# A change to a kernel

A Trainium2 kernel in Tile for eight cores. Each change is traced through the code before it is run; then its result is given, and at the end why.

## The reference

~~~python
import math
import jax, jax.numpy as jnp
from jax import lax
import numpy as np
D_MODEL = 1024
BATCH = 1
SEQ = 1024
DEPTH = 2
CHUNK = 64
N_A_LAYERS = DEPTH // 2
N_B_LAYERS = DEPTH - N_A_LAYERS
RET_HEADS = 8
RET_QK_DIM = D_MODEL // RET_HEADS
RET_V_DIM = 2 * RET_QK_DIM
RET_QK_WIDTH = RET_HEADS * RET_QK_DIM
RET_WIDTH = RET_HEADS * RET_V_DIM
RET_IN_WIDTH = 2 * RET_QK_WIDTH + 2 * RET_WIDTH
DIFF_HEADS = 8
DIFF_HEAD_DIM = D_MODEL // (2 * DIFF_HEADS)
DIFF_V_DIM = 2 * DIFF_HEAD_DIM
DIFF_QK_WIDTH = DIFF_HEADS * 2 * DIFF_HEAD_DIM
DIFF_WIDTH = DIFF_HEADS * DIFF_V_DIM
DIFF_IN_WIDTH = DIFF_QK_WIDTH + DIFF_WIDTH
KV_WIDTH = DIFF_QK_WIDTH + DIFF_WIDTH
ROPE_THETA = 10000.0
Q_BLOCK = 128
EPS = 1e-6
kernel_name = "yoco_retention_diffattn_sandwich"
def rmsnorm(x, g):
    xf = x.astype(jnp.float32)
    y = xf * lax.rsqrt(jnp.mean(xf * xf, axis=-1, keepdims=True) + EPS)
    return (y * g.astype(jnp.float32)).astype(x.dtype)
def rope(x):
    s, dim = x.shape[1], x.shape[-1]
    half = dim // 2
    inv = ROPE_THETA ** (-jnp.arange(half, dtype=jnp.float32) / half)
    ang = jnp.arange(s, dtype=jnp.float32)[:, None] * inv[None, :]
    shape = (1, s) + (1,) * (x.ndim - 3) + (half,)
    cos = jnp.cos(ang).reshape(shape)
    sin = jnp.sin(ang).reshape(shape)
    xf = x.astype(jnp.float32)
    x1, x2 = xf[..., :half], xf[..., half:]
    return jnp.concatenate([x1 * cos - x2 * sin, x1 * sin + x2 * cos], axis=-1).astype(x.dtype)
def retention(q, k, v):
    b, s, h, dk = q.shape
    dv = v.shape[-1]
    n = s // CHUNK
    log_gamma = jnp.log1p(-jnp.exp2(-5.0 - jnp.arange(h, dtype=jnp.float32)))
    pos = jnp.arange(CHUNK, dtype=jnp.float32)
    diff = pos[:, None] - pos[None, :]
    decay_mask = jnp.where(diff[None] >= 0,
                           jnp.exp(jnp.maximum(diff, 0.0)[None] * log_gamma[:, None, None]),
                           0.0)
    q_decay = jnp.exp((pos[None, :] + 1.0) * log_gamma[:, None])[:, :, None]
    k_decay = jnp.exp((CHUNK - 1.0 - pos[None, :]) * log_gamma[:, None])[:, :, None]
    chunk_decay = jnp.exp(CHUNK * log_gamma)[None, :, None, None]
    def to_chunks(t):
        return t.astype(jnp.float32).reshape(b, n, CHUNK, h, t.shape[-1]).transpose(1, 0, 3, 2, 4)
    qc = to_chunks(q)
    kc = to_chunks(k) * (dk ** -0.5)
    vc = to_chunks(v)
    scores = jnp.einsum('nbhid,nbhjd->nbhij', qc, kc) * decay_mask[None, None]
    intra = jnp.einsum('nbhij,nbhje->nbhie', scores, vc)
    def step(state, inp):
        q_i, k_i, v_i = inp
        inter = jnp.einsum('bhcd,bhde->bhce', q_i * q_decay, state)
        state = state * chunk_decay + jnp.einsum('bhcd,bhce->bhde', k_i * k_decay, v_i)
        return state, inter
    state0 = jnp.zeros((b, h, dk, dv), jnp.float32)
    _, inter = lax.scan(step, state0, (qc, kc, vc))
    o = (intra + inter).transpose(1, 0, 3, 2, 4).reshape(b, s, h, dv)
    mu = jnp.mean(o, axis=-1, keepdims=True)
    var = jnp.mean(jnp.square(o - mu), axis=-1, keepdims=True)
    return (o - mu) * lax.rsqrt(var + EPS)
def diff_attention(q, k, v, lam):
    b, s, h, _, dh = q.shape
    dv = v.shape[-1]
    nblk = s // Q_BLOCK
    scale = dh ** -0.5
    qb = q.reshape(b, nblk, Q_BLOCK, h, 2, dh).transpose(1, 0, 2, 3, 4, 5)
    kf = k.astype(jnp.float32)
    vf = v.astype(jnp.float32)
    key_chunk = jnp.arange(s) // CHUNK
    neg = jnp.finfo(jnp.float32).min
    def block(args):
        q_i, i = args
        q_chunk = (i * Q_BLOCK + jnp.arange(Q_BLOCK)) // CHUNK
        mask = key_chunk[None, :] <= q_chunk[:, None]
        sc = jnp.einsum('bqhtd,bkhtd->bhtqk', q_i.astype(jnp.float32), kf) * scale
        p = jax.nn.softmax(jnp.where(mask, sc, neg), axis=-1)
        w = p[:, :, 0] - lam * p[:, :, 1]
        return jnp.einsum('bhqk,bkhe->bqhe', w, vf)
    out = lax.map(block, (qb, jnp.arange(nblk)))
    return out.transpose(1, 0, 2, 3, 4).reshape(b, s, h, dv)
def setup_float32(seed: int = 0) -> dict:
    key = jax.random.key(0)
    ks = jax.random.split(key, 16)
    f32 = jnp.float32
    def nrm(k, shape, scale):
        return jax.random.normal(k, shape, f32) * scale
    return {
        "x": nrm(ks[0], (BATCH, SEQ, D_MODEL), 1.0),
        "pre_norm": 1.0 + nrm(ks[1], (DEPTH, D_MODEL), 0.02),
        "post_norm": 1.0 + nrm(ks[2], (DEPTH, D_MODEL), 0.02),
        "w_in_a": nrm(ks[3], (N_A_LAYERS, D_MODEL, RET_IN_WIDTH), D_MODEL ** -0.5),
        "w_out_a": nrm(ks[4], (N_A_LAYERS, RET_WIDTH, D_MODEL), RET_WIDTH ** -0.5),
        "kv_norm": 1.0 + nrm(ks[5], (D_MODEL,), 0.02),
        "w_kv": nrm(ks[6], (D_MODEL, KV_WIDTH), D_MODEL ** -0.5),
        "w_in_b": nrm(ks[7], (N_B_LAYERS, D_MODEL, DIFF_IN_WIDTH), D_MODEL ** -0.5),
        "lam_q1": nrm(ks[8], (N_B_LAYERS, DIFF_HEAD_DIM), 0.1),
        "lam_k1": nrm(ks[9], (N_B_LAYERS, DIFF_HEAD_DIM), 0.1),
        "lam_q2": nrm(ks[10], (N_B_LAYERS, DIFF_HEAD_DIM), 0.1),
        "lam_k2": nrm(ks[11], (N_B_LAYERS, DIFF_HEAD_DIM), 0.1),
        "sub_norm_b": 1.0 + nrm(ks[12], (N_B_LAYERS, DIFF_V_DIM), 0.02),
        "w_out_b": nrm(ks[13], (N_B_LAYERS, DIFF_WIDTH, D_MODEL), DIFF_WIDTH ** -0.5),
    }
def reference_float32(x, pre_norm, post_norm, w_in_a, w_out_a, kv_norm, w_kv, w_in_b,
              lam_q1, lam_k1, lam_q2, lam_k2, sub_norm_b, w_out_b):
    b, s, _ = x.shape
    k_shared = None
    v_shared = None
    for layer in range(DEPTH):
        h = rmsnorm(x, pre_norm[layer])
        if layer < N_A_LAYERS:
            proj = h @ w_in_a[layer]
            q = proj[..., :RET_QK_WIDTH].reshape(b, s, RET_HEADS, RET_QK_DIM)
            k = proj[..., RET_QK_WIDTH:2 * RET_QK_WIDTH].reshape(b, s, RET_HEADS, RET_QK_DIM)
            v = proj[..., 2 * RET_QK_WIDTH:2 * RET_QK_WIDTH + RET_WIDTH].reshape(b, s, RET_HEADS, RET_V_DIM)
            gate = proj[..., 2 * RET_QK_WIDTH + RET_WIDTH:]
            o = retention(rope(q), rope(k), v).reshape(b, s, RET_WIDTH)
            y = (o.astype(x.dtype) * jax.nn.silu(gate)) @ w_out_a[layer]
        else:
            j = layer - N_A_LAYERS
            if k_shared is None:
                kv = rmsnorm(x, kv_norm) @ w_kv
                k_shared = rope(kv[..., :DIFF_QK_WIDTH].reshape(b, s, DIFF_HEADS, 2, DIFF_HEAD_DIM))
                v_shared = kv[..., DIFF_QK_WIDTH:].reshape(b, s, DIFF_HEADS, DIFF_V_DIM)
            lambda_init = 0.8 - 0.6 * math.exp(-0.3 * layer)
            lam = (jnp.exp(jnp.sum(lam_q1[j].astype(jnp.float32) * lam_k1[j].astype(jnp.float32)))
                   - jnp.exp(jnp.sum(lam_q2[j].astype(jnp.float32) * lam_k2[j].astype(jnp.float32)))
                   + lambda_init)
            proj = h @ w_in_b[layer - N_A_LAYERS]
            q = rope(proj[..., :DIFF_QK_WIDTH].reshape(b, s, DIFF_HEADS, 2, DIFF_HEAD_DIM))
            gate = proj[..., DIFF_QK_WIDTH:]
            o = diff_attention(q, k_shared, v_shared, lam)
            o = rmsnorm(o, sub_norm_b[j]) * (1.0 - lambda_init)
            o = o.reshape(b, s, DIFF_WIDTH).astype(x.dtype)
            y = (o * jax.nn.silu(gate)) @ w_out_b[j]
        x = x + rmsnorm(y, post_norm[layer])
    return x
_drawn_inputs = setup_float32
def setup_float32(seed=0):
    import zlib
    import numpy as np
    out = dict(_drawn_inputs(seed))
    spreads = {}
    factors = {'kv_norm': 3.019, 'lam_k1': 8.0, 'lam_q2': 8.0, 'sub_norm_b': 5.363}
    for name, (base, spread) in spreads.items():
        noise = np.random.default_rng([zlib.crc32(name.encode()), seed]).standard_normal(out[name].shape)
        drawn = base * np.exp(spread * noise) if base else spread * noise
        out[name] = __import__('jax').numpy.asarray(drawn.astype(out[name].dtype))
    for name, factor in factors.items():
        out[name] = (out[name] * factor).astype(out[name].dtype)
    return out
def setup_inputs():
    return {k: jnp.asarray(v).astype(jnp.bfloat16) for k, v in setup_float32(0).items()}
def reference(**inputs):
    out = reference_float32(**{k: v.astype(jnp.float32) for k, v in inputs.items()})
    return jax.tree.map(lambda v: v.astype(jnp.bfloat16), out)
~~~

## The kernel

This version passes the check below.

~~~python
import math
import numpy as np
import concourse.bass as bass
from concourse import mybir
FP = mybir.dt.float32
BF = mybir.dt.bfloat16
ACT = mybir.ActivationFunctionType
ALU = mybir.AluOpType
AX = mybir.AxisListType
S = 1024
D = 1024
P = 128
NT = 8
EPS = 1e-6
LAMBDA_INIT = 0.8 - 0.6 * math.exp(-0.3)
NEG = -1.0e30
def input_shard_spec():
    return {}
def _tables():
    pos = np.arange(S, dtype=np.float32)
    out = []
    for half in (64, 32):
        inv = (10000.0 ** (-np.arange(half, dtype=np.float32) / half)).astype(np.float32)
        ang = pos[:, None] * inv[None, :]
        cs = np.stack([np.cos(ang), np.sin(ang)], axis=1)
        out.append(np.ascontiguousarray(cs.reshape(NT, P, 2, half).transpose(1, 0, 2, 3)).astype(np.float32))
    h = np.arange(8, dtype=np.float64)
    lg = np.log1p(-np.exp2(-5.0 - h))
    p = np.arange(S, dtype=np.float64) - 512.0
    dq = np.exp(p[None, :] * lg[:, None])
    dk = np.exp(-p[None, :] * lg[:, None]) * (128.0 ** -0.5)
    dec = np.stack([dq, dk], axis=-1).reshape(8, NT, P, 2).transpose(0, 2, 1, 3)
    out.append(np.ascontiguousarray(dec).astype(np.float32))
    return out
def kernel(tc, ins, outs):
    nc = tc.nc
    out = outs[0]
    x = ins["x"][0]
    w_in_a, w_out_a = ins["w_in_a"][0], ins["w_out_a"][0]
    w_kv, w_in_b, w_out_b = ins["w_kv"], ins["w_in_b"][0], ins["w_out_b"][0]
    groups = [list(range(8))]
    V, A, PE, G = nc.vector, nc.scalar, nc.tensor, nc.gpsimd
    csa_np, csb_np, dec_np = _tables()
    csa_d = nc.inline_tensor(csa_np.reshape(P, -1), name="csa_tab")
    csb_d = nc.inline_tensor(csb_np.reshape(P, -1), name="csb_tab")
    dec_d = nc.inline_tensor(dec_np.reshape(8 * P, -1), name="dec_tab")
    pid = nc.partition_id()
    from contextlib import ExitStack
    with ExitStack() as es:
        cp = es.enter_context(tc.sbuf_pool(name="const", bufs=1))
        wp = es.enter_context(tc.sbuf_pool(name="work", bufs=2))
        ps = es.enter_context(tc.psum_pool(name="ps", bufs=1))
        def big():
            return ps.tile([P, 1024], FP, name="big", tag="big", bufs=2)
        def tb():
            return ps.tile([P, 8, P], BF, name="tb", tag="tb", bufs=1)
        def mf(n):
            return ps.tile([P, n], FP, name="mf", tag="m", bufs=2)
        def mb(n):
            return ps.tile([P, n], BF, name="mb", tag="m", bufs=2)
        xt = [cp.tile([P, D], BF, name=f"x{t}") for t in range(NT)]
        wa = [cp.tile([P, 4, 768], BF, name=f"wa{g}") for g in range(2)]
        g0 = cp.tile([P, 8], BF, name="g0")
        nc.sync.dma_start(out=xt[0][:], in_=x[0:P])
        A.dma_start(out=g0[:], in_=ins["pre_norm"][0].rearrange("(k p) -> p k", p=P))
        def load_wa(g):
            rows = w_in_a[g * 512:(g + 1) * 512].rearrange("(k p) c -> p k c", p=P)
            for i, (o, base, n) in enumerate([(0, 0, 128), (128, 1024, 128), (256, 2048, 256), (512, 4096, 256)]):
                (nc.sync, A)[i % 2].dma_start(out=wa[g][:, :, o:o + n], in_=rows[:, :, bass.ds(pid * n + base, n)])
        load_wa(0)
        csa = cp.tile([P, NT, 2, 64], FP, name="csa")
        dec = cp.tile([P, NT, 2], FP, name="dec")
        A.dma_start(out=csa[:].rearrange("p a b c -> p (a b c)"), in_=csa_d[:, :])
        A.dma_start(out=dec[:].rearrange("p a b -> p (a b)"), in_=dec_d[bass.ds(pid * P, P), :])
        nc.sync.dma_start(out=xt[1][:], in_=x[P:2 * P])
        load_wa(1)
        for t in range(2, NT):
            nc.sync.dma_start(out=xt[t][:], in_=x[t * P:(t + 1) * P])
        xo = cp.tile([P, D], BF, name="xo")
        nc.sync.dma_start(out=xo[:], in_=x[bass.ds(pid * P, P), :])
        gp = [cp.tile([P, D], BF, name=f"gp{i}") for i in range(2)]
        nc.sync.dma_start(out=gp[0][:], in_=ins["post_norm"][0:1].to_broadcast([P, D]))
        woa = [cp.tile([P, 4, D], BF, name=f"woa{i}") for i in range(4)]
        for i in range(4):
            nc.sync.dma_start(out=woa[i][:], in_=w_out_a[i * 512:(i + 1) * 512].rearrange("(k p) c -> p k c", p=P))
        wb = cp.tile([P, 8, 512], BF, name="wb")
        for seg, (src, base) in enumerate([(w_in_b, 0), (w_kv, 0), (w_kv, 1024), (w_in_b, 1024)]):
            nc.sync.dma_start(
                out=wb[:, :, seg * P:(seg + 1) * P],
                in_=src.rearrange("(k p) c -> p k c", p=P)[:, :, bass.ds(pid * P + base, P)],
            )
        g1 = cp.tile([P, 8], BF, name="g1")
        gk = cp.tile([P, 8], BF, name="gk")
        nc.sync.dma_start(out=g1[:], in_=ins["pre_norm"][1].rearrange("(k p) -> p k", p=P))
        nc.sync.dma_start(out=gk[:], in_=ins["kv_norm"].rearrange("(k p) -> p k", p=P))
        gsb = cp.tile([P, 1], BF, name="gsb")
        nc.sync.dma_start(out=gsb[:], in_=ins["sub_norm_b"].rearrange("o p -> p o"))
        csb = cp.tile([P, NT, 2, 32], FP, name="csb")
        nc.sync.dma_start(out=csb[:].rearrange("p a b c -> p (a b c)"), in_=csb_d[:, :])
        lamv = cp.tile([P, 4, 64], BF, name="lamv")
        for i, n in enumerate(["lam_q1", "lam_k1", "lam_q2", "lam_k2"]):
            nc.sync.dma_start(out=lamv[:, i, :], in_=ins[n][0:1].to_broadcast([P, 64]))
        nc.sync.dma_start(out=gp[1][:], in_=ins["post_norm"][1:2].to_broadcast([P, D]))
        wob = [cp.tile([P, 4, D], BF, name=f"wob{i}") for i in range(2)]
        for i in range(2):
            nc.sync.dma_start(out=wob[i][:], in_=w_out_b[i * 512:(i + 1) * 512].rearrange("(k p) c -> p k c", p=P))
        ident = cp.tile([P, P], BF, name="ident")
        G.memset(ident[:], 1.0)
        G.affine_select(out=ident[:], in_=ident[:], compare_op=ALU.is_equal, fill=0.0, base=0,
                        pattern=[[-1, P]], channel_multiplier=1)
        cmask = cp.tile([P, P], BF, name="cmask")
        G.memset(cmask[:], 1.0)
        G.affine_select(out=cmask[:], in_=cmask[:], compare_op=ALU.is_ge, fill=0.0, base=0,
                        pattern=[[1, P]], channel_multiplier=-1)
        mhalf = cp.tile([P, 1], FP, name="mhalf")
        G.memset(mhalf[:], -0.5)
        mrow = cp.tile([1, P], BF, name="mrow")
        G.memset(mrow[:, 0:64], NEG)
        G.memset(mrow[:, 64:128], 0.0)
        orow = cp.tile([1, 64], BF, name="orow")
        G.memset(orow[:], 1.0)
        def rsqrt_from(dst, ss, n, tag):
            ms = wp.tile([P, 1], FP, name="ms", tag=tag)
            V.tensor_scalar(ms[:], ss, 1.0 / n, EPS, ALU.mult, ALU.add)
            G.tensor_tensor(dst, ms[:], mhalf[:], ALU.pow)
        was = wa
        g0f = cp.tile([P, 8], FP, name="g0f")
        V.tensor_copy(g0f[:], g0[:])
        for g in range(2):
            for j in range(4):
                k = 4 * g + j
                junk = wp.tile([P, 256], BF, name="junk", tag="junk")
                sm = wp.tile([P, 1], FP, name="sm", tag="sm")
                A.activation(junk[:], wa[g][:, j, 256:512], ACT.Copy, accum_out=sm[:])
                mn = wp.tile([P, 1], FP, name="mn", tag="mn")
                V.tensor_scalar_mul(mn[:], sm[:], 1.0 / 256)
                V.tensor_scalar(was[g][:, j, 256:512], wa[g][:, j, 256:512], mn[:], g0f[:, k:k + 1],
                                ALU.subtract, ALU.mult)
                V.tensor_scalar_mul(was[g][:, j, 0:256], wa[g][:, j, 0:256], g0f[:, k:k + 1])
                V.tensor_scalar_mul(was[g][:, j, 512:768], wa[g][:, j, 512:768], g0f[:, k:k + 1])
        oT = cp.tile([P, 8, 2, P], BF, name="oT")
        oTr = cp.tile([P, 8, 2, P], BF, name="oTr")
        x1T = cp.tile([P, 8, P], BF, name="x1T")
        x1Ta = cp.tile([P, 8, 8, P], BF, name="x1Ta")
        r1 = cp.tile([P, 1], FP, name="r1")
        r1a = cp.tile([P, 8, 1], FP, name="r1a")
        snd2 = cp.tile([P, 8, P], BF, name="snd2")
        rcv2 = cp.tile([P, 8, P], BF, name="rcv2")
        x2 = cp.tile([P, D], BF, name="x2")
        x2a = cp.tile([P, 8, D], BF, name="x2a")
        state = ps.tile([P, 256], FP, name="state", tag="st", bufs=1)
        cc = es.enter_context(tc.collective(
            replica_groups=groups,
            shared_outs=[oTr[:], x1Ta[:], r1a[:], rcv2[:], x2a[:]], sems=8))
        for t in range(NT):
            xT = wp.tile([P, 8, P], BF, name="xT", tag="xT")
            pt = tb()
            for k in range(8):
                PE.transpose(pt[:, k, :], xt[t][:, k * P:(k + 1) * P], ident[:])
            V.tensor_copy(xT[:, 0:4, :], pt[:, 0:4, :])
            A.copy(xT[:, 4:8, :], pt[:, 4:8, :])
            ss = wp.tile([P, 1], FP, name="ssx", tag="ssx")
            sq = wp.tile([P, D], BF, name="sqx", tag="sqx")
            A.activation(sq[:], xt[t][:], ACT.Square, accum_out=ss[:])
            rs = wp.tile([P, 1], FP, name="rsx", tag="rsx")
            rsqrt_from(rs[:], ss[:], D, "msx")
            rd = wp.tile([P, 2], FP, name="rd", tag="rd")
            V.tensor_scalar_mul(rd[:], dec[:, t, :], rs[:])
            pj = big()
            for k in range(8):
                wk = was[k // 4][:, k % 4, :]
                PE.matmul(pj[:, 0:512], xT[:, k, :], wk[:, 0:512], start=(k == 0), stop=(k == 7))
                PE.matmul(pj[:, 512:768], xT[:, k, :], wk[:, 512:768], start=(k == 0), stop=(k == 7))
            t1 = wp.tile([P, 2, 2, 64], FP, name="t1", tag="t1")
            u = wp.tile([P, 2, 2, 64], FP, name="u", tag="u")
            for i in range(2):
                src = pj[:, i * P:(i + 1) * P].rearrange("p (h c) -> p h c", h=2)
                V.scalar_tensor_tensor(t1[:, i], src, rd[:, i:i + 1],
                                       csa[:, t, 0:1, :].to_broadcast([P, 2, 64]), ALU.mult, ALU.mult)
                V.scalar_tensor_tensor(u[:, i], src, rd[:, i:i + 1],
                                       csa[:, t, 1:2, :].to_broadcast([P, 2, 64]), ALU.mult, ALU.mult)
            qk = wp.tile([P, 2, 2, 64], BF, name="qk", tag="qk")
            V.tensor_tensor(qk[:, :, 0, :], t1[:, :, 0, :], u[:, :, 1, :], ALU.subtract)
            V.tensor_tensor(qk[:, :, 1, :], t1[:, :, 1, :], u[:, :, 0, :], ALU.add)
            v = wp.tile([P, 256], BF, name="v", tag="v")
            A.activation(v[:], pj[:, 256:512], ACT.Copy, scale=rs[:])
            sg = wp.tile([P, 256], BF, name="sg", tag="sg")
            A.activation(sg[:], pj[:, 512:768], ACT.Silu, scale=rs[:])
            pq = mb(256)
            for i in range(2):
                PE.transpose(pq[:, i * P:(i + 1) * P], qk[:, i].rearrange("p h c -> p (h c)"), ident[:])
            qkT = wp.tile([P, 2, P], BF, name="qkT", tag="qkT")
            V.tensor_copy(qkT[:].rearrange("p a b -> p (a b)"), pq[:])
            psc = mf(P)
            PE.matmul(psc[:], qkT[:, 1, :], qkT[:, 0, :], start=True, stop=True)
            sT = wp.tile([P, P], BF, name="sT", tag="sT")
            V.tensor_tensor(sT[:], psc[:], cmask[:], ALU.mult)
            po = mf(256)
            if t > 0:
                PE.matmul(po[:], qkT[:, 0, :], st_bf[:], start=True, stop=False)
            PE.matmul(po[:], sT[:], v[:], start=(t == 0), stop=True)
            if t < NT - 1:
                PE.matmul(state[:], qk[:, 1].rearrange("p h c -> p (h c)"), v[:], start=(t == 0), stop=True,
                          skip_group_check=True)
                st_bf = wp.tile([P, 256], BF, name="st_bf", tag="st_bf")
                A.copy(st_bf[:], state[:])
            so = wp.tile([P, 1], FP, name="so", tag="so")
            sqo = wp.tile([P, 256], BF, name="sqo", tag="sqo")
            A.activation(sqo[:], po[:], ACT.Square, accum_out=so[:])
            ro = wp.tile([P, 1], FP, name="ro", tag="ro")
            rsqrt_from(ro[:], so[:], 256, "mso")
            og = wp.tile([P, 256], BF, name="og", tag="og")
            V.scalar_tensor_tensor(og[:], po[:], ro[:], sg[:], ALU.mult, ALU.mult)
            pot = mb(256)
            for i in range(2):
                PE.transpose(pot[:, i * P:(i + 1) * P], og[:, i * P:(i + 1) * P], ident[:])
            V.tensor_copy(oT[:, t].rearrange("p a b -> p (a b)"), pot[:])
        g1f = cp.tile([P, 8], FP, name="g1f")
        V.tensor_copy(g1f[:], g1[:])
        gkf = cp.tile([P, 8], FP, name="gkf")
        V.tensor_copy(gkf[:], gk[:])
        g1q = cp.tile([P, 8], FP, name="g1q")
        V.tensor_scalar_mul(g1q[:], g1[:], 0.125)
        for k in range(8):
            G.tensor_scalar_mul(wb[:, k, 0:128], wb[:, k, 0:128], g1q[:, k:k + 1])
            G.tensor_scalar_mul(wb[:, k, 128:384], wb[:, k, 128:384], gkf[:, k:k + 1])
            G.tensor_scalar_mul(wb[:, k, 384:512], wb[:, k, 384:512], g1f[:, k:k + 1])
        gsf = cp.tile([P, 1], FP, name="gsf")
        V.tensor_scalar_mul(gsf[:], gsb[:], 1.0 - LAMBDA_INIT)
        cc.remote_dma_broadcast_einops(
            oTr[:].rearrange("p r h c -> p r (h c)"), oT[:].rearrange("p s h c -> p s (h c)"),
            remote_sem=cc.sems[0], rearrange="R p S f -> S p R f")
        cc.wait_inc(cc.sems[0], 16, acquire=[oTr[:]])
        def out_proj(lhs, rhs, nk, gpost, resid, dst):
            y = big()
            ss2 = wp.tile([P, 2], FP, name="ss2", tag="ss2")
            gy = wp.tile([P, D], FP, name="gy", tag="gy", bufs=1)
            for h in range(2):
                sl = slice(h * 512, (h + 1) * 512)
                for k in range(nk):
                    PE.matmul(y[:, sl], lhs(k), rhs(k)[:, sl], start=(k == 0), stop=(k == nk - 1))
                sq = wp.tile([P, 512], BF, name="sqy", tag="sqy")
                A.activation(sq[:], y[:, sl], ACT.Square, accum_out=ss2[:, h:h + 1])
                V.tensor_tensor(gy[:, sl], y[:, sl], gpost[:, sl], ALU.mult)
            ssum = wp.tile([P, 1], FP, name="ssum", tag="ssum")
            V.tensor_add(ssum[:], ss2[:, 0:1], ss2[:, 1:2])
            ry = wp.tile([P, 1], FP, name="ry", tag="ry")
            rsqrt_from(ry[:], ssum[:], D, "msy")
            for h in range(2):
                sl = slice(h * 512, (h + 1) * 512)
                V.scalar_tensor_tensor(dst[:, sl], gy[:, sl], ry[:], resid[:, sl], ALU.mult, ALU.add)
            return gy, ry
        x1b = cp.tile([P, D], BF, name="x1b")
        gy1, ry1 = out_proj(lambda k: oTr[:, k // 2, k % 2, :], lambda k: woa[k // 4][:, k % 4, :], 16,
                            gp[0], xo, x1b)
        x1f = cp.tile([P, D], FP, name="x1f")
        pt = tb()
        for j in range(4):
            for k in (2 * j, 2 * j + 1):
                PE.transpose(pt[:, k, :], x1b[:, k * P:(k + 1) * P], ident[:])
            if j % 2 == 0:
                V.tensor_copy(x1T[:, 2 * j:2 * j + 2, :], pt[:, 2 * j:2 * j + 2, :])
            else:
                A.copy(x1T[:, 2 * j:2 * j + 2, :], pt[:, 2 * j:2 * j + 2, :])
            cc.remote_dma_broadcast_einops(
                x1Ta[:, :, 2 * j:2 * j + 2, :].rearrange("p r k c -> p r (k c)"),
                x1T[:, 2 * j:2 * j + 2, :].rearrange("p k c -> p (k c)"),
                remote_sem=cc.sems[1 + j], repeat="R p f -> S p R f")
        ss1 = wp.tile([P, 1], FP, name="ss1", tag="ss1")
        sq1 = wp.tile([P, D], BF, name="sq1", tag="sqx")
        A.activation(sq1[:], x1b[:], ACT.Square, accum_out=ss1[:])
        rsqrt_from(r1[:], ss1[:], D, "ms1")
        cc.remote_dma_broadcast_einops(r1a[:], r1[:], remote_sem=cc.sems[5], repeat="R p f -> S p R f")
        for j in range(4):
            cc.wait_inc(cc.sems[1 + j], 16, acquire=[x1Ta[:, :, 2 * j:2 * j + 2, :]])
        cc.wait_inc(cc.sems[5], 16, acquire=[r1a[:]])
        V.scalar_tensor_tensor(x1f[:], gy1[:], ry1[:], xo[:], ALU.mult, ALU.add)
        lp = wp.tile([P, 2], FP, name="lp", tag="lp")
        lj = wp.tile([P, 2, 64], FP, name="lj", tag="lj")
        V.tensor_tensor(lj[:], lamv[:].rearrange("p (a b) c -> p a b c", b=2)[:, :, 0, :],
                        lamv[:].rearrange("p (a b) c -> p a b c", b=2)[:, :, 1, :], ALU.mult)
        V.reduce_sum(lp[:], lj[:], axis=AX.X)
        le = wp.tile([P, 2], FP, name="le", tag="le")
        A.activation(le[:], lp[:], ACT.Exp)
        nlam = cp.tile([P, 1], FP, name="nlam")
        V.tensor_sub(nlam[:], le[:, 1:2], le[:, 0:1])
        V.tensor_scalar_add(nlam[:], nlam[:], -LAMBDA_INIT)
        r1h = cp.tile([P, 8], FP, name="r1h")
        V.tensor_scalar_mul(r1h[:], r1a[:, :, 0], 0.5)
        qT = cp.tile([P, NT, P], BF, name="qT")
        kT = cp.tile([P, NT * P], BF, name="kT")
        vb = cp.tile([P, NT, P], BF, name="vb")
        gs = cp.tile([P, NT, P], BF, name="gs")
        def b_evac(t, pj):
            r = r1a[:, t, :]
            t1 = wp.tile([P, 8, 32], FP, name="t1b", tag="t1")
            u = wp.tile([P, 8, 32], FP, name="ub", tag="u")
            src = pj[:, 0:256].rearrange("p (g c) -> p g c", g=8)
            V.scalar_tensor_tensor(t1[:], src, r, csb[:, t, 0:1, :].to_broadcast([P, 8, 32]), ALU.mult, ALU.mult)
            V.scalar_tensor_tensor(u[:], src, r, csb[:, t, 1:2, :].to_broadcast([P, 8, 32]), ALU.mult, ALU.mult)
            qk = wp.tile([P, 4, 2, 32], BF, name="qkb", tag="qk")
            t1v = t1[:].rearrange("p (g h) c -> p g h c", h=2)
            uv = u[:].rearrange("p (g h) c -> p g h c", h=2)
            V.tensor_tensor(qk[:, :, 0, :], t1v[:, :, 0, :], uv[:, :, 1, :], ALU.subtract)
            V.tensor_tensor(qk[:, :, 1, :], t1v[:, :, 1, :], uv[:, :, 0, :], ALU.add)
            A.activation(vb[:, t, :], pj[:, 256:384], ACT.Copy, scale=r)
            th = wp.tile([P, P], FP, name="th", tag="th")
            A.activation(th[:], pj[:, 384:512], ACT.Tanh, scale=r1h[:, t:t + 1])
            V.scalar_tensor_tensor(gs[:, t, :], th[:], 1.0, pj[:, 384:512], ALU.add, ALU.mult)
            pq = mb(256)
            for i in range(2):
                PE.transpose(pq[:, i * P:(i + 1) * P], qk[:, 2 * i:2 * i + 2].rearrange("p g h c -> p (g h c)"), ident[:])
            V.tensor_copy(qT[:, t, :], pq[:, 0:P])
            A.copy(kT[:, t * P:(t + 1) * P], pq[:, P:2 * P])
        def attn(t):
            n = (t + 1) * P
            e, sm = [], []
            for c in range(2):
                lo, hi = 64 * c, 64 * c + 64
                sc = big()
                for n0 in range(0, n, 512):
                    n1 = min(n, n0 + 512)
                    PE.matmul(sc[:, n0:n1], qT[lo:hi, t, :], kT[lo:hi, n0:n1], start=True, stop=True)
                PE.matmul(sc[:, n - 64:n], mrow[:], orow[:], start=False, stop=True, skip_group_check=True)
                nm = wp.tile([P, 1], FP, name="nm", tag=f"nm{c}")
                V.tensor_reduce(nm[:], sc[:, 0:n], AX.X, ALU.max, negate=True)
                ec = wp.tile([P, S], BF, name="ec", tag=f"e{c}")
                s_ = wp.tile([P, 1], FP, name="s_", tag=f"s{c}")
                A.activation(ec[:, 0:n], sc[:, 0:n], ACT.Exp, bias=nm[:], accum_out=s_[:])
                e.append(ec)
                sm.append(s_)
            rc = wp.tile([P, 2], FP, name="rc", tag="rc")
            V.reciprocal(rc[:, 0:1], sm[0][:])
            V.reciprocal(rc[:, 1:2], sm[1][:])
            ratio = wp.tile([P, 1], FP, name="ratio", tag="ratio")
            V.scalar_tensor_tensor(ratio[:], sm[0][:], nlam[:], rc[:, 1:2], ALU.mult, ALU.mult)
            w = wp.tile([P, S], BF, name="w", tag="w")
            V.scalar_tensor_tensor(w[:, 0:n], e[1][:, 0:n], ratio[:], e[0][:, 0:n], ALU.mult, ALU.add)
            pt = tb()
            for b in range(t + 1):
                PE.transpose(pt[:, b, :], w[:, b * P:(b + 1) * P], ident[:])
            wT = wp.tile([P, 8, P], BF, name="wT", tag="xT")
            hb = (t + 1) // 2
            if hb:
                V.tensor_copy(wT[:, 0:hb, :], pt[:, 0:hb, :])
            A.copy(wT[:, hb:t + 1, :], pt[:, hb:t + 1, :])
            po = mf(P)
            for b in range(t + 1):
                PE.matmul(po[:], wT[:, b, :], vb[:, b, :], start=(b == 0), stop=(b == t))
            so = wp.tile([P, 1], FP, name="sob", tag="so")
            sqo = wp.tile([P, P], BF, name="sqob", tag="sqo")
            A.activation(sqo[:], po[:], ACT.Square, scale=rc[:, 0:1], accum_out=so[:])
            ro = wp.tile([P, 1], FP, name="rob", tag="ro")
            rsqrt_from(ro[:], so[:], P, "mso")
            f1 = wp.tile([P, 1], FP, name="f1", tag="f1")
            V.scalar_tensor_tensor(f1[:], ro[:], rc[:, 0:1], r1h[:, t:t + 1], ALU.mult, ALU.mult)
            og = wp.tile([P, P], BF, name="ogb", tag="og")
            V.scalar_tensor_tensor(og[:], po[:], f1[:], gs[:, t, :], ALU.mult, ALU.mult)
            pot = mb(P)
            PE.transpose(pot[:], og[:], ident[:])
            V.tensor_scalar_mul(snd2[:, t, :], pot[:], gsf[:])
        pjs = [big() for _ in range(2)]
        for k in range(8):
            for t in range(4):
                PE.matmul(pjs[t // 2][:, (t % 2) * 512:(t % 2 + 1) * 512], x1Ta[:, t, k, :], wb[:, k, :],
                          start=(k == 0), stop=(k == 7))
        for t in range(4):
            b_evac(t, pjs[t // 2][:, (t % 2) * 512:(t % 2 + 1) * 512])
        for t in range(4, 8):
            pj = ps.tile([P, 512], FP, name="pjb", tag="st", bufs=1)
            for k in range(8):
                PE.matmul(pj[:], x1Ta[:, t, k, :], wb[:, k, :], start=(k == 0), stop=(k == 7))
            b_evac(t, pj[:])
            attn(t - 4)
        for t in range(4, 8):
            attn(t)
        cc.remote_dma_broadcast_einops(rcv2[:], snd2[:], remote_sem=cc.sems[6], rearrange="R p S f -> S p R f")
        cc.wait_inc(cc.sems[6], 16, acquire=[rcv2[:]])
        out_proj(lambda k: rcv2[:, k, :], lambda k: wob[k // 4][:, k % 4, :], 8, gp[1], x1f, x2)
        cc.remote_dma_broadcast_einops(x2a[:], x2[:], remote_sem=cc.sems[7], repeat="R p f -> S p R f")
        cc.wait_inc(cc.sems[7], 16, acquire=[x2a[:]])
        ov = out[0].rearrange("(r p) f -> p r f", r=8)
        nc.sync.dma_start(out=ov[:, 0:4], in_=x2a[:, 0:4])
        A.dma_start(out=ov[:, 4:8], in_=x2a[:, 4:8])
~~~

## The check

Each version is built for the chip and then run in the instruction-level simulator with its race detector on. The run must end, and the outputs must be finite and agree with the reference within bounds. A version can fail by a data race, a semaphore race, a deadlock, NaN or inf, wrong values, a read of memory that it has not written, or a refusal by the build. The simulator fills memory that was never written with NaN and refuses most reads of bytes that still belong to an earlier tile. Tile gives a tile its slot at its first write; tiles of one tag take their slots in the order in which the code first writes them, while other ready work may be reordered; a deadlock over slots is found when the kernel is built. The race detector takes semaphore waits and drains, with what follows from them, as order. Queue order serves between TensorE's matmuls and transposes, except in the row-tile case below; on another engine it does not order a compute instruction's write after an earlier compute instruction's read, whatever the distance. It also counts as data races, when nothing orders them, two engines on one PSUM bank and 32-partition quadrant, reads included; two matmuls from different row tiles of one tiling mode into one bank and quadrant; and two Pool instructions in which different Q7 cores both read or both write the same 16 partitions, the cores being counted from each operand's start partition. A wait on an engine's compute instruction covers its earlier compute instructions. Most reads of SBUF or PSUM bytes last written under another tensor's name are refused, padding included.

## Change 1, to the kernel above

~~~diff
--- before.py
+++ after.py
@@ -50,14 +50,12 @@
         cp = es.enter_context(tc.sbuf_pool(name="const", bufs=1))
         wp = es.enter_context(tc.sbuf_pool(name="work", bufs=2))
         ps = es.enter_context(tc.psum_pool(name="ps", bufs=1))
-        def big():
-            return ps.tile([P, 1024], FP, name="big", tag="big", bufs=2)
-        def tb():
-            return ps.tile([P, 8, P], BF, name="tb", tag="tb", bufs=1)
-        def mf(n):
-            return ps.tile([P, n], FP, name="mf", tag="m", bufs=2)
-        def mb(n):
-            return ps.tile([P, n], BF, name="mb", tag="m", bufs=2)
+        def s1():
+            return ps.tile([P, 512], FP, name="s1", tag="s1", bufs=2)
+        def s2(n=512, dt=FP):
+            return ps.tile([P, n], dt, name="s2", tag="s2", bufs=3)
+        def mt(n, dt):
+            return ps.tile([P, n], dt, name="mt", tag="m", bufs=2)
         xt = [cp.tile([P, D], BF, name=f"x{t}") for t in range(NT)]
         wa = [cp.tile([P, 4, 768], BF, name=f"wa{g}") for g in range(2)]
         g0 = cp.tile([P, 8], BF, name="g0")
@@ -65,15 +63,15 @@
         A.dma_start(out=g0[:], in_=ins["pre_norm"][0].rearrange("(k p) -> p k", p=P))
         def load_wa(g):
             rows = w_in_a[g * 512:(g + 1) * 512].rearrange("(k p) c -> p k c", p=P)
-            for i, (o, base, n) in enumerate([(0, 0, 128), (128, 1024, 128), (256, 2048, 256), (512, 4096, 256)]):
-                (nc.sync, A)[i % 2].dma_start(out=wa[g][:, :, o:o + n], in_=rows[:, :, bass.ds(pid * n + base, n)])
+            for i, (o, base, n) in enumerate([(0, 0, 128), (512, 2048, 256), (128, 1024, 128), (256, 4096, 256)]):
+                nc.sync.dma_start(out=wa[g][:, :, o:o + n], in_=rows[:, :, bass.ds(pid * n + base, n)])
         load_wa(0)
         csa = cp.tile([P, NT, 2, 64], FP, name="csa")
         dec = cp.tile([P, NT, 2], FP, name="dec")
-        A.dma_start(out=csa[:].rearrange("p a b c -> p (a b c)"), in_=csa_d[:, :])
-        A.dma_start(out=dec[:].rearrange("p a b -> p (a b)"), in_=dec_d[bass.ds(pid * P, P), :])
         nc.sync.dma_start(out=xt[1][:], in_=x[P:2 * P])
         load_wa(1)
+        nc.sync.dma_start(out=dec[:].rearrange("p a b -> p (a b)"), in_=dec_d[bass.ds(pid * P, P), :])
+        nc.sync.dma_start(out=csa[:].rearrange("p a b c -> p (a b c)"), in_=csa_d[:, :])
         for t in range(2, NT):
             nc.sync.dma_start(out=xt[t][:], in_=x[t * P:(t + 1) * P])
         xo = cp.tile([P, D], BF, name="xo")
@@ -114,16 +112,19 @@
                         pattern=[[1, P]], channel_multiplier=-1)
         mhalf = cp.tile([P, 1], FP, name="mhalf")
         G.memset(mhalf[:], -0.5)
-        mrow = cp.tile([1, P], BF, name="mrow")
-        G.memset(mrow[:, 0:64], NEG)
-        G.memset(mrow[:, 64:128], 0.0)
-        orow = cp.tile([1, 64], BF, name="orow")
-        G.memset(orow[:], 1.0)
+        ones = cp.tile([P, P], BF, name="ones")
+        G.memset(ones[:], 1.0)
+        mq = cp.tile([P, P], BF, name="mq")
+        mk = cp.tile([P, P], BF, name="mk")
+        G.memset(mq[:], 0.0)
+        G.memset(mk[:], 0.0)
+        for r in (0, 64):
+            G.memset(mq[r:r + 1, 0:64], NEG)
+            G.memset(mk[r:r + 1, 64:128], NEG)
         def rsqrt_from(dst, ss, n, tag):
             ms = wp.tile([P, 1], FP, name="ms", tag=tag)
             V.tensor_scalar(ms[:], ss, 1.0 / n, EPS, ALU.mult, ALU.add)
             G.tensor_tensor(dst, ms[:], mhalf[:], ALU.pow)
-        was = wa
         g0f = cp.tile([P, 8], FP, name="g0f")
         V.tensor_copy(g0f[:], g0[:])
         for g in range(2):
@@ -131,13 +132,12 @@
                 k = 4 * g + j
                 junk = wp.tile([P, 256], BF, name="junk", tag="junk")
                 sm = wp.tile([P, 1], FP, name="sm", tag="sm")
-                A.activation(junk[:], wa[g][:, j, 256:512], ACT.Copy, accum_out=sm[:])
+                A.activation(junk[:], wa[g][:, j, 512:768], ACT.Copy, accum_out=sm[:])
                 mn = wp.tile([P, 1], FP, name="mn", tag="mn")
                 V.tensor_scalar_mul(mn[:], sm[:], 1.0 / 256)
-                V.tensor_scalar(was[g][:, j, 256:512], wa[g][:, j, 256:512], mn[:], g0f[:, k:k + 1],
+                V.tensor_scalar_mul(wa[g][:, j, 0:512], wa[g][:, j, 0:512], g0f[:, k:k + 1])
+                V.tensor_scalar(wa[g][:, j, 512:768], wa[g][:, j, 512:768], mn[:], g0f[:, k:k + 1],
                                 ALU.subtract, ALU.mult)
-                V.tensor_scalar_mul(was[g][:, j, 0:256], wa[g][:, j, 0:256], g0f[:, k:k + 1])
-                V.tensor_scalar_mul(was[g][:, j, 512:768], wa[g][:, j, 512:768], g0f[:, k:k + 1])
         oT = cp.tile([P, 8, 2, P], BF, name="oT")
         oTr = cp.tile([P, 8, 2, P], BF, name="oTr")
         x1T = cp.tile([P, 8, P], BF, name="x1T")
@@ -148,13 +148,13 @@
         rcv2 = cp.tile([P, 8, P], BF, name="rcv2")
         x2 = cp.tile([P, D], BF, name="x2")
         x2a = cp.tile([P, 8, D], BF, name="x2a")
-        state = ps.tile([P, 256], FP, name="state", tag="st", bufs=1)
+        state = ps.tile([P, 256], FP, name="state", tag="pj", bufs=1)
         cc = es.enter_context(tc.collective(
             replica_groups=groups,
             shared_outs=[oTr[:], x1Ta[:], r1a[:], rcv2[:], x2a[:]], sems=8))
         for t in range(NT):
             xT = wp.tile([P, 8, P], BF, name="xT", tag="xT")
-            pt = tb()
+            pt = s2(1024, BF).rearrange("p (k c) -> p k c", k=8)
             for k in range(8):
                 PE.transpose(pt[:, k, :], xt[t][:, k * P:(k + 1) * P], ident[:])
             V.tensor_copy(xT[:, 0:4, :], pt[:, 0:4, :])
@@ -166,11 +166,12 @@
             rsqrt_from(rs[:], ss[:], D, "msx")
             rd = wp.tile([P, 2], FP, name="rd", tag="rd")
             V.tensor_scalar_mul(rd[:], dec[:, t, :], rs[:])
-            pj = big()
+            pj = s1()
+            pv = s2(256)
             for k in range(8):
-                wk = was[k // 4][:, k % 4, :]
-                PE.matmul(pj[:, 0:512], xT[:, k, :], wk[:, 0:512], start=(k == 0), stop=(k == 7))
-                PE.matmul(pj[:, 512:768], xT[:, k, :], wk[:, 512:768], start=(k == 0), stop=(k == 7))
+                wk = wa[k // 4][:, k % 4, :]
+                PE.matmul(pj[:], xT[:, k, :], wk[:, 0:512], start=(k == 0), stop=(k == 7))
+                PE.matmul(pv[:], xT[:, k, :], wk[:, 512:768], start=(k == 0), stop=(k == 7))
             t1 = wp.tile([P, 2, 2, 64], FP, name="t1", tag="t1")
             u = wp.tile([P, 2, 2, 64], FP, name="u", tag="u")
             for i in range(2):
@@ -180,22 +181,22 @@
                 V.scalar_tensor_tensor(u[:, i], src, rd[:, i:i + 1],
                                        csa[:, t, 1:2, :].to_broadcast([P, 2, 64]), ALU.mult, ALU.mult)
             qk = wp.tile([P, 2, 2, 64], BF, name="qk", tag="qk")
-            V.tensor_tensor(qk[:, :, 0, :], t1[:, :, 0, :], u[:, :, 1, :], ALU.subtract)
-            V.tensor_tensor(qk[:, :, 1, :], t1[:, :, 1, :], u[:, :, 0, :], ALU.add)
+            G.tensor_tensor(qk[:, :, 0, :], t1[:, :, 0, :], u[:, :, 1, :], ALU.subtract)
+            G.tensor_tensor(qk[:, :, 1, :], t1[:, :, 1, :], u[:, :, 0, :], ALU.add)
             v = wp.tile([P, 256], BF, name="v", tag="v")
-            A.activation(v[:], pj[:, 256:512], ACT.Copy, scale=rs[:])
+            A.activation(v[:], pv[:], ACT.Copy, scale=rs[:])
             sg = wp.tile([P, 256], BF, name="sg", tag="sg")
-            A.activation(sg[:], pj[:, 512:768], ACT.Silu, scale=rs[:])
-            pq = mb(256)
+            A.activation(sg[:], pj[:, 256:512], ACT.Silu, scale=rs[:])
+            pq = mt(256, BF)
             for i in range(2):
                 PE.transpose(pq[:, i * P:(i + 1) * P], qk[:, i].rearrange("p h c -> p (h c)"), ident[:])
             qkT = wp.tile([P, 2, P], BF, name="qkT", tag="qkT")
             V.tensor_copy(qkT[:].rearrange("p a b -> p (a b)"), pq[:])
-            psc = mf(P)
+            psc = mt(P, FP)
             PE.matmul(psc[:], qkT[:, 1, :], qkT[:, 0, :], start=True, stop=True)
             sT = wp.tile([P, P], BF, name="sT", tag="sT")
             V.tensor_tensor(sT[:], psc[:], cmask[:], ALU.mult)
-            po = mf(256)
+            po = mt(256, FP)
             if t > 0:
                 PE.matmul(po[:], qkT[:, 0, :], st_bf[:], start=True, stop=False)
             PE.matmul(po[:], sT[:], v[:], start=(t == 0), stop=True)
@@ -211,7 +212,7 @@
             rsqrt_from(ro[:], so[:], 256, "mso")
             og = wp.tile([P, 256], BF, name="og", tag="og")
             V.scalar_tensor_tensor(og[:], po[:], ro[:], sg[:], ALU.mult, ALU.mult)
-            pot = mb(256)
+            pot = mt(256, BF)
             for i in range(2):
                 PE.transpose(pot[:, i * P:(i + 1) * P], og[:, i * P:(i + 1) * P], ident[:])
             V.tensor_copy(oT[:, t].rearrange("p a b -> p (a b)"), pot[:])
@@ -222,9 +223,9 @@
         g1q = cp.tile([P, 8], FP, name="g1q")
         V.tensor_scalar_mul(g1q[:], g1[:], 0.125)
         for k in range(8):
-            G.tensor_scalar_mul(wb[:, k, 0:128], wb[:, k, 0:128], g1q[:, k:k + 1])
-            G.tensor_scalar_mul(wb[:, k, 128:384], wb[:, k, 128:384], gkf[:, k:k + 1])
-            G.tensor_scalar_mul(wb[:, k, 384:512], wb[:, k, 384:512], g1f[:, k:k + 1])
+            V.tensor_scalar_mul(wb[:, k, 0:128], wb[:, k, 0:128], g1q[:, k:k + 1])
+            V.tensor_scalar_mul(wb[:, k, 128:384], wb[:, k, 128:384], gkf[:, k:k + 1])
+            V.tensor_scalar_mul(wb[:, k, 384:512], wb[:, k, 384:512], g1f[:, k:k + 1])
         gsf = cp.tile([P, 1], FP, name="gsf")
         V.tensor_scalar_mul(gsf[:], gsb[:], 1.0 - LAMBDA_INIT)
         cc.remote_dma_broadcast_einops(
@@ -232,16 +233,17 @@
             remote_sem=cc.sems[0], rearrange="R p S f -> S p R f")
         cc.wait_inc(cc.sems[0], 16, acquire=[oTr[:]])
         def out_proj(lhs, rhs, nk, gpost, resid, dst):
-            y = big()
+            ys = [s1(), s1()]
             ss2 = wp.tile([P, 2], FP, name="ss2", tag="ss2")
             gy = wp.tile([P, D], FP, name="gy", tag="gy", bufs=1)
             for h in range(2):
                 sl = slice(h * 512, (h + 1) * 512)
+                y = ys[h]
                 for k in range(nk):
-                    PE.matmul(y[:, sl], lhs(k), rhs(k)[:, sl], start=(k == 0), stop=(k == nk - 1))
+                    PE.matmul(y[:], lhs(k), rhs(k)[:, sl], start=(k == 0), stop=(k == nk - 1))
                 sq = wp.tile([P, 512], BF, name="sqy", tag="sqy")
-                A.activation(sq[:], y[:, sl], ACT.Square, accum_out=ss2[:, h:h + 1])
-                V.tensor_tensor(gy[:, sl], y[:, sl], gpost[:, sl], ALU.mult)
+                A.activation(sq[:], y[:], ACT.Square, accum_out=ss2[:, h:h + 1])
+                V.tensor_tensor(gy[:, sl], y[:], gpost[:, sl], ALU.mult)
             ssum = wp.tile([P, 1], FP, name="ssum", tag="ssum")
             V.tensor_add(ssum[:], ss2[:, 0:1], ss2[:, 1:2])
             ry = wp.tile([P, 1], FP, name="ry", tag="ry")
@@ -254,7 +256,7 @@
         gy1, ry1 = out_proj(lambda k: oTr[:, k // 2, k % 2, :], lambda k: woa[k // 4][:, k % 4, :], 16,
                             gp[0], xo, x1b)
         x1f = cp.tile([P, D], FP, name="x1f")
-        pt = tb()
+        pt = s2(1024, BF).rearrange("p (k c) -> p k c", k=8)
         for j in range(4):
             for k in (2 * j, 2 * j + 1):
                 PE.transpose(pt[:, k, :], x1b[:, k * P:(k + 1) * P], ident[:])
@@ -287,9 +289,15 @@
         V.tensor_scalar_add(nlam[:], nlam[:], -LAMBDA_INIT)
         r1h = cp.tile([P, 8], FP, name="r1h")
         V.tensor_scalar_mul(r1h[:], r1a[:, :, 0], 0.5)
-        qT = cp.tile([P, NT, P], BF, name="qT")
-        kT = cp.tile([P, NT * P], BF, name="kT")
-        vb = cp.tile([P, NT, P], BF, name="vb")
+        fb = cp.tile([P, 8], FP, name="fb")
+        V.tensor_tensor(fb[:], r1h[:], r1h[:], ALU.mult)
+        V.reciprocal(fb[:], fb[:])
+        fa = cp.tile([P, 8], FP, name="fa")
+        V.tensor_scalar_mul(fa[:], fb[:], 1.0 / P)
+        V.tensor_scalar_mul(fb[:], fb[:], EPS)
+        qkT = cp.tile([P, NT, 2, P], BF, name="qkTb")
+        v1 = cp.tile([P, NT, 132], BF, name="v1")
+        G.memset(v1[:, :, 128:129], 1.0)
         gs = cp.tile([P, NT, P], BF, name="gs")
         def b_evac(t, pj):
             r = r1a[:, t, :]
@@ -301,73 +309,86 @@
             qk = wp.tile([P, 4, 2, 32], BF, name="qkb", tag="qk")
             t1v = t1[:].rearrange("p (g h) c -> p g h c", h=2)
             uv = u[:].rearrange("p (g h) c -> p g h c", h=2)
-            V.tensor_tensor(qk[:, :, 0, :], t1v[:, :, 0, :], uv[:, :, 1, :], ALU.subtract)
-            V.tensor_tensor(qk[:, :, 1, :], t1v[:, :, 1, :], uv[:, :, 0, :], ALU.add)
-            A.activation(vb[:, t, :], pj[:, 256:384], ACT.Copy, scale=r)
+            G.tensor_tensor(qk[:, :, 0, :], t1v[:, :, 0, :], uv[:, :, 1, :], ALU.subtract)
+            G.tensor_tensor(qk[:, :, 1, :], t1v[:, :, 1, :], uv[:, :, 0, :], ALU.add)
+            A.activation(v1[:, t, 0:P], pj[:, 256:384], ACT.Copy, scale=r)
             th = wp.tile([P, P], FP, name="th", tag="th")
             A.activation(th[:], pj[:, 384:512], ACT.Tanh, scale=r1h[:, t:t + 1])
             V.scalar_tensor_tensor(gs[:, t, :], th[:], 1.0, pj[:, 384:512], ALU.add, ALU.mult)
-            pq = mb(256)
+            pq = mt(256, BF)
             for i in range(2):
                 PE.transpose(pq[:, i * P:(i + 1) * P], qk[:, 2 * i:2 * i + 2].rearrange("p g h c -> p (g h c)"), ident[:])
-            V.tensor_copy(qT[:, t, :], pq[:, 0:P])
-            A.copy(kT[:, t * P:(t + 1) * P], pq[:, P:2 * P])
+            A.copy(qkT[:, t].rearrange("p a c -> p (a c)"), pq[:])
         def attn(t):
-            n = (t + 1) * P
-            e, sm = [], []
+            nb = t + 1
+            halves = [(b0, min(nb, b0 + 4)) for b0 in range(0, nb, 4)]
+            nm = wp.tile([P, 2, 2], FP, name="nm", tag="nm")
+            for hi_, (b0, b1) in enumerate(halves):
+                sc = [s1(), s1()]
+                last = b1 == nb
+                for c in range(2):
+                    PE.matmul(sc[c][:, 0:(b1 - b0) * P], qkT[64 * c:64 * c + 64, t, 0, :],
+                              qkT[64 * c:64 * c + 64, b0:b1, 1, :], start=True, stop=True)
+                if last:
+                    for c in range(2):
+                        PE.matmul(sc[c][:, (b1 - b0) * P - 64:(b1 - b0) * P], mq[64 * c:64 * c + 64, :],
+                                  ones[64 * c:64 * c + 64, 0:64], start=False, stop=True, skip_group_check=True)
+                for c in range(2):
+                    V.tensor_reduce(nm[:, c, hi_:hi_ + 1], sc[c][:, 0:(b1 - b0) * P], AX.X, ALU.max, negate=True)
+            if len(halves) == 2:
+                V.tensor_tensor(nm[:, :, 0], nm[:, :, 0], nm[:, :, 1], ALU.min)
+            dg = wp.tile([P, 2, P], BF, name="dg", tag="dg")
             for c in range(2):
-                lo, hi = 64 * c, 64 * c + 64
-                sc = big()
-                for n0 in range(0, n, 512):
-                    n1 = min(n, n0 + 512)
-                    PE.matmul(sc[:, n0:n1], qT[lo:hi, t, :], kT[lo:hi, n0:n1], start=True, stop=True)
-                PE.matmul(sc[:, n - 64:n], mrow[:], orow[:], start=False, stop=True, skip_group_check=True)
-                nm = wp.tile([P, 1], FP, name="nm", tag=f"nm{c}")
-                V.tensor_reduce(nm[:], sc[:, 0:n], AX.X, ALU.max, negate=True)
-                ec = wp.tile([P, S], BF, name="ec", tag=f"e{c}")
-                s_ = wp.tile([P, 1], FP, name="s_", tag=f"s{c}")
-                A.activation(ec[:, 0:n], sc[:, 0:n], ACT.Exp, bias=nm[:], accum_out=s_[:])
-                e.append(ec)
-                sm.append(s_)
+                G.tensor_scalar_mul(dg[:, c, :], ident[:], nm[:, c, 0:1])
+            pT = wp.tile([P, 2, 8, P], BF, name="pT", tag="pT")
+            for b0, b1 in halves:
+                st = [s2(), s2()]
+                n = (b1 - b0) * P
+                for b in range(b0, b1):
+                    for c in range(2):
+                        PE.matmul(st[c][:, (b - b0) * P:(b - b0 + 1) * P], qkT[64 * c:64 * c + 64, b, 1, :],
+                                  qkT[64 * c:64 * c + 64, t, 0, :], start=True, stop=False, skip_group_check=True)
+                if b1 == nb:
+                    for c in range(2):
+                        PE.matmul(st[c][:, n - P:n - 64], mk[64 * c:64 * c + 64, :],
+                                  ones[64 * c:64 * c + 64, 0:64], start=False, stop=False, skip_group_check=True)
+                for c in range(2):
+                    PE.matmul(st[c][:, 0:n], ones[:], dg[:, c:c + 1, :].to_broadcast([P, b1 - b0, P]),
+                              start=False, stop=True, skip_group_check=True)
+                for c in range(2):
+                    A.activation(pT[:, c, b0:b1, :].rearrange("p b q -> p (b q)"), st[c][:, 0:n], ACT.Exp)
+            po = mt(264, FP).rearrange("p (c e) -> p c e", c=2)
+            for c in range(2):
+                for b in range(nb):
+                    PE.matmul(po[:, c, 0:129], pT[:, c, b, :], v1[:, b, 0:129], start=(b == 0), stop=(b == t))
             rc = wp.tile([P, 2], FP, name="rc", tag="rc")
-            V.reciprocal(rc[:, 0:1], sm[0][:])
-            V.reciprocal(rc[:, 1:2], sm[1][:])
-            ratio = wp.tile([P, 1], FP, name="ratio", tag="ratio")
-            V.scalar_tensor_tensor(ratio[:], sm[0][:], nlam[:], rc[:, 1:2], ALU.mult, ALU.mult)
-            w = wp.tile([P, S], BF, name="w", tag="w")
-            V.scalar_tensor_tensor(w[:, 0:n], e[1][:, 0:n], ratio[:], e[0][:, 0:n], ALU.mult, ALU.add)
-            pt = tb()
-            for b in range(t + 1):
-                PE.transpose(pt[:, b, :], w[:, b * P:(b + 1) * P], ident[:])
-            wT = wp.tile([P, 8, P], BF, name="wT", tag="xT")
-            hb = (t + 1) // 2
-            if hb:
-                V.tensor_copy(wT[:, 0:hb, :], pt[:, 0:hb, :])
-            A.copy(wT[:, hb:t + 1, :], pt[:, hb:t + 1, :])
-            po = mf(P)
-            for b in range(t + 1):
-                PE.matmul(po[:], wT[:, b, :], vb[:, b, :], start=(b == 0), stop=(b == t))
+            V.reciprocal(rc[:], po[:, :, 128])
+            nr = wp.tile([P, 1], FP, name="nr", tag="nr")
+            V.tensor_tensor(nr[:], rc[:, 1:2], nlam[:], ALU.mult)
+            oa = wp.tile([P, P], FP, name="oa", tag="oa")
+            A.activation(oa[:], po[:, 0, 0:P], ACT.Copy, scale=rc[:, 0:1])
+            o = wp.tile([P, P], FP, name="o", tag="o")
+            V.scalar_tensor_tensor(o[:], po[:, 1, 0:P], nr[:], oa[:], ALU.mult, ALU.add)
             so = wp.tile([P, 1], FP, name="sob", tag="so")
             sqo = wp.tile([P, P], BF, name="sqob", tag="sqo")
-            A.activation(sqo[:], po[:], ACT.Square, scale=rc[:, 0:1], accum_out=so[:])
+            A.activation(sqo[:], o[:], ACT.Square, accum_out=so[:])
+            ms = wp.tile([P, 1], FP, name="msb", tag="msb")
+            V.tensor_scalar(ms[:], so[:], fa[:, t:t + 1], fb[:, t:t + 1], ALU.mult, ALU.add)
             ro = wp.tile([P, 1], FP, name="rob", tag="ro")
-            rsqrt_from(ro[:], so[:], P, "mso")
-            f1 = wp.tile([P, 1], FP, name="f1", tag="f1")
-            V.scalar_tensor_tensor(f1[:], ro[:], rc[:, 0:1], r1h[:, t:t + 1], ALU.mult, ALU.mult)
+            G.tensor_tensor(ro[:], ms[:], mhalf[:], ALU.pow)
             og = wp.tile([P, P], BF, name="ogb", tag="og")
-            V.scalar_tensor_tensor(og[:], po[:], f1[:], gs[:, t, :], ALU.mult, ALU.mult)
-            pot = mb(P)
+            V.scalar_tensor_tensor(og[:], o[:], ro[:], gs[:, t, :], ALU.mult, ALU.mult)
+            pot = mt(P, BF)
             PE.transpose(pot[:], og[:], ident[:])
             V.tensor_scalar_mul(snd2[:, t, :], pot[:], gsf[:])
-        pjs = [big() for _ in range(2)]
+        pjs = [s1(), s1(), s2(), s2()]
         for k in range(8):
             for t in range(4):
-                PE.matmul(pjs[t // 2][:, (t % 2) * 512:(t % 2 + 1) * 512], x1Ta[:, t, k, :], wb[:, k, :],
-                          start=(k == 0), stop=(k == 7))
+                PE.matmul(pjs[t][:], x1Ta[:, t, k, :], wb[:, k, :], start=(k == 0), stop=(k == 7))
         for t in range(4):
-            b_evac(t, pjs[t // 2][:, (t % 2) * 512:(t % 2 + 1) * 512])
+            b_evac(t, pjs[t][:])
         for t in range(4, 8):
-            pj = ps.tile([P, 512], FP, name="pjb", tag="st", bufs=1)
+            pj = ps.tile([P, 512], FP, name="pjb", tag="pj", bufs=1)
             for k in range(8):
                 PE.matmul(pj[:], x1Ta[:, t, k, :], wb[:, k, :], start=(k == 0), stop=(k == 7))
             b_evac(t, pj[:])
~~~

### Trace

1. Hunks in order.
 - PSUM pools become tags s1 (2 slots), s2 (3), m (2) and pj (1), each tile at most one 2 KiB bank.
 - `load_wa` reorders columns; the csa and dec loads move to the sync queue.
 - mrow and orow give way to `ones`, `mq`, `mk`.
 - Weight centring moves to columns 512:768.
 - `state` takes tag pj.
 - Layer A splits the projection into `pj` and `pv`, and the qk combination goes to GpSimd.
 - The wb scaling moves to VectorE.
 - `out_proj` uses two s1 tiles, and `pt` is an s2 tile.
 - New `fa`, `fb`, `qkT`, `v1`; `b_evac` stores into `qkT` and `v1`.
 - `attn` is rewritten: a max pass, then transposed scores, then a bias matmul, exp, and a product with v that has a ones column.
 - `pjs` becomes four one-bank tiles.

2. PSUM space. 2 + 3 + 2 + 1 = 8 banks. `s2(1024, BF)` is 2048 bytes, `s2()` 2048, and `mt(264, FP)` 1056. All fit, and every matmul output stays in one bank.

3. Column order. Offsets are q 0:128, k 128:256, gate 256:512 (base 4096) and v 512:768 (base 2048). The reference puts v at 2048 and gate at 4096. `pj[:, 256:512]` feeds Silu and `pv` feeds v; the mean is subtracted from 512:768. These agree.

4. Do slots deadlock? In layer A an s2 slot goes to pt, then pv; each is released by its evacuation. In `attn(4)`, the first half takes both s1 slots, the two reductions free them, and the second half takes them again. st takes two of three s2 slots, freed by Exp. `pjs` takes two s1 and two s2, all freed by the `b_evac` calls before any attn. `state` is last read by the copy at t=6, and then pjb takes the slot. No cycle is seen.

5. New Pool writes: `G.memset(mq[:], 0.0)` and then `G.memset(mq[r:r + 1, 0:64], NEG)` with r=64. Counted from start partitions, core 4 writes partition 64 in the first and core 0 in the second. Is that unordered? The two memsets overlap in one tile, so Tile records a write-after-write dependency, and Tile generates the semaphores for its tracked dependencies. The printed lines do not show the emitted wait, so a small risk stays.

6. GpSimd operands, t1, u, qk, ident, nm and dg among them, all lie in SBUF, so no PSUM operand reaches that engine. The VectorE ops each read at most one PSUM tensor: `o` reads po plus oa, `nr` reads rc and nlam. `fa` and `fb` are both fp32 pointer scalars. Legal.

7. The max pass. At t=1, nb=2 and halves=[(0,2)]. `sc[c][:, 0:256]` is one matmul with start=True, so all 256 columns have their bits set. Then the mq matmul, start=False, adds to columns 192:256; the row is NEG for q<64, which masks the later key chunk for the early queries. That is right. Row tile 64c goes only to sc[c], in its own bank, so the two row tiles do not meet. `negate=True` gives minus the max, and for two halves ALU.min of the negatives gives minus the larger. Right.

8. The bias operand. `dg[:, c, :]` is ident scaled per partition by nm, so `ones.T @ dg` gives nm[q] in every key row. Rounding nm to bf16 scales a query's numerators and its denominator alike, so it cancels. Right in intent.

9. The transposed scores, traced with bits. Lines:
 `PE.matmul(st[c][:, (b - b0) * P:(b - b0 + 1) * P], ..., start=True, stop=False, skip_group_check=True)`
 and then
 `PE.matmul(st[c][:, 0:n], ones[:], ..., start=False, stop=True, skip_group_check=True)`.
 The suspicion: does each start=True spare the neighbouring blocks? By the Trainium skill's page on PSUM, a first matmul clears the written bits of the whole 2 KiB bank on the quadrants it writes, not only of its own columns.
 - t=0: one block, b=0. Bits 0:128 set; the mk matmul adds in 0:64; the bias adds over 0:128. Right.
 - t=1: b=0 sets the bits of columns 0:128. b=1, start=True, clears the bank's bits and sets 128:256. The data in 0:128 remains, its bits now clear. The mk matmul hits columns 128:192, where bits are set, and adds. The bias over 0:256 adds in 128:256 but overwrites 0:128, since the bits there are clear. Block 0's scores are lost; it holds nm[q] alone.
 - t=4: halves (0,4) and (4,5). In the first, b=0,1,2 lose their bits in turn and only b=3 keeps its scores; the second half is right.
 - t=7: both halves lose three of four blocks, so six of eight key blocks hold only nm[q].
 `skip_group_check=True` on these lines leaves no group check to be expected here.

10. What follows in value. For lost blocks Exp gives exp(nm[q]), the same weight for each of 128 keys, in place of exp(score − max). The row max is generally positive over hundreds of scores, so the value is a small finite number. Denominators stay positive, because the ones column sums the same pT: either a lost block contributes exp(nm) > 0 or the kept blocks do. No NaN arises. But the attention of every token tile t≥1 ignores the scores of most earlier keys. The head output is then normalised by the sub-norm, so the error is not damped by a small scale, and the post norm brings y to unit size beside x.

11. Remaining places.
 - po: c=0 finishes its group before c=1's start=True clears the bank's bits; no later matmul adds to c=0, so its data stands.
 - v1: column 128 is set by `G.memset(v1[:, :, 128:129], 1.0)` and 0:128 by the Copy; 129:132 are never read.
 - The nm second column is read only when there are two halves.
 - fa, fb: the pow of so·fa+fb gives r1h·(so/P+EPS)^-0.5, which supplies the factor for gs. Right.
 - The full-height bias matmul and the 64-row ones share a bank but not a tiling mode, and each bank sees only one 64-row tile per use.

12. Weighing. The bank-wide clear in step 9 is certain on every schedule: seven of eight query tiles lose scores, and the values stay finite. The Pool memset pair in step 5 is only a possible race and Tile's dependency tracking should order it. The three-dimensional moving operands are a minor build risk. The forecast is that the version builds, runs to the end without a race, and disagrees with the reference in the outputs.

Verdict before the run: it gives wrong values (chance of passing: 4 in 100).

### Result

The version gave wrong values.

~~~text
AssertionError: relative error 5.702789e-01 > 2e-2
assert 0.5702788834862011 < 0.02
~~~

## Trying a fix

Step 9 found this fault. The relative error 5.702789e-01 against 2e-2 comes from `start=True` on every `b`. A repair can clear each `st[c]` bank once, at `b == b0`; later blocks then overwrite clear bits, and mask and bias add wherever they write.

~~~diff
--- before.py
+++ after.py
@@ -348,5 +348,5 @@
                     for c in range(2):
                         PE.matmul(st[c][:, (b - b0) * P:(b - b0 + 1) * P], qkT[64 * c:64 * c + 64, b, 1, :],
-                                  qkT[64 * c:64 * c + 64, t, 0, :], start=True, stop=False, skip_group_check=True)
+                                  qkT[64 * c:64 * c + 64, t, 0, :], start=(b == b0), stop=False, skip_group_check=True)
                 if b1 == nb:
                     for c in range(2):
~~~

Only block b0 clears the bank, and in the code it comes before the other blocks. Their columns are then overwritten with bits set, and the mk and bias matmuls add to all of them. No tile or slot changes. The remaining risk is a second numerical fault behind the large error, or a reordering of the disjoint block writes; both look small, since the max pass, po and the fa/fb arithmetic hold. Chance of passing: 88 in 100.

The patched version passed the check.

The run confirms that clearing each `st[c]` bank once per half brings the outputs within the bound; the patched version was not run on a chip. The patch cures the fault, adds no order and gives up no part of the change. The forecast's words that the mk matmuls "add to all of them" are false: they write only `st[c][:, n - P:n - 64]`; only the bias covers every block. No other printed place needs the same mend.

## Why change 1 failed

The rule is from the Trainium skill's PSUM page: a `first_mm` matmul clears the written bits of the whole 2 KiB bank on the quadrants it writes, and a matmul without it overwrites where the bit is clear. A chip would be harmed: the page measured the clear on trn2 and says no error is raised.

In the earlier kernel, each score chunk filled its own bank with one start, and the mask matmul touched only the last chunk's columns.

The trace in hindsight. The forecast was right, by the real cause. Step 9 decided it and holds: it followed the written bits through t=0, 1, 4 and 7.

Step 5's doubt about the paired memsets of `mq`, also present in `mk`, is settled for the checker: the patched version keeps those lines and passes. The build doubt over three-dimensional moving operands is settled likewise. Step 4's slot walk and step 11's two-group `po` also stand in the patched version. Step 5 rested partly on waits that are not printed.

To carry over. When several column blocks share a PSUM bank and a later non-start matmul must add to a block, check that no other block's `start=True` on the same quadrants comes between that block's matmul and the add, since each start clears the written bits of the whole bank on its quadrants.
